# A change to a kernel

A Trainium2 kernel in raw Bass. Each change is traced through the code before it is run; then its result is given, and at the end why.

## The inputs

From the reference program:

~~~python
D_MODEL = 1024
BATCH = 1
SEQ = 256
DEPTH = 1
DEC_BATCH = 8
DEC_SEQ = 16
PAST_LEN = 256
CHUNK = 64
META = 16
HEAD_DIM = 64
MIX_WIDTH = D_MODEL
FOX_WIDTH = MIX_WIDTH // 2
FOX_HEADS = FOX_WIDTH // HEAD_DIM
DIFF_WIDTH = MIX_WIDTH - FOX_WIDTH
DIFF_HEADS = DIFF_WIDTH // (2 * HEAD_DIM)
N_IN = 3 * FOX_WIDTH + FOX_HEADS + 3 * DIFF_WIDTH
SPLITS = [int(i) for i in np.cumsum([FOX_WIDTH, FOX_WIDTH, FOX_WIDTH, FOX_HEADS, DIFF_WIDTH, DIFF_WIDTH, DIFF_WIDTH])[:-1]]
ROPE_THETA = 10000.0
Q_BLOCK = 128
N_EXPERTS = 32
TOP_K = 4
D_FF = D_MODEL
SWIGLU_LIMIT = 7.0
SWIGLU_ALPHA = 1.702
MOE_BLOCK = 128
RMS_EPS = 1e-6
FORGET_BIAS_INIT = 3.0
GAIN_NOISE = 0.01
LAMBDA_STD = 0.1
ROUTER_BIAS_STD = 0.01
BIAS_STD = 0.01
kernel_name = 'fox_diff_hybrid_stream_step'
F32 = jnp.float32
_drawn_inputs = setup_inputs
def setup_inputs(seed: int = 0) -> dict:
    key = jax.random.key(seed)
    ks = iter(jax.random.split(key, 32))
    def normal(shape, scale=1.0):
        return scale * jax.random.normal(next(ks), shape, F32)
    def gain(shape):
        return 1.0 + GAIN_NOISE * normal(shape)
    return {
        'x_prompt': normal((BATCH, SEQ, D_MODEL)),
        'x_sample': normal((DEC_BATCH, DEC_SEQ, D_MODEL)),
        'cache_fox_k': normal((DEPTH, DEC_BATCH, PAST_LEN, FOX_HEADS, HEAD_DIM)),
        'cache_fox_v': normal((DEPTH, DEC_BATCH, PAST_LEN, FOX_HEADS, HEAD_DIM)),
        'cache_fox_logf': jax.nn.log_sigmoid(FORGET_BIAS_INIT + normal((DEPTH, DEC_BATCH, PAST_LEN, FOX_HEADS))),
        'cache_diff_k': normal((DEPTH, DEC_BATCH, PAST_LEN, DIFF_HEADS, 2 * HEAD_DIM)),
        'cache_diff_v': normal((DEPTH, DEC_BATCH, PAST_LEN, DIFF_HEADS, 2 * HEAD_DIM)),
        'meta_tokens': normal((META, D_MODEL)),
        'attn_norm': gain((DEPTH, D_MODEL)),
        'w_in': normal((DEPTH, D_MODEL, N_IN), D_MODEL ** -0.5),
        'b_forget': FORGET_BIAS_INIT + normal((DEPTH, FOX_HEADS), 0.1),
        'fox_q_norm': gain((DEPTH, HEAD_DIM)),
        'fox_k_norm': gain((DEPTH, HEAD_DIM)),
        'diff_q_norm': gain((DEPTH, HEAD_DIM)),
        'diff_k_norm': gain((DEPTH, HEAD_DIM)),
        'lambda_q1': normal((DEPTH, HEAD_DIM), LAMBDA_STD),
        'lambda_k1': normal((DEPTH, HEAD_DIM), LAMBDA_STD),
        'lambda_q2': normal((DEPTH, HEAD_DIM), LAMBDA_STD),
        'lambda_k2': normal((DEPTH, HEAD_DIM), LAMBDA_STD),
        'diff_out_norm': gain((DEPTH, 2 * HEAD_DIM)),
        'w_out': normal((DEPTH, MIX_WIDTH, D_MODEL), MIX_WIDTH ** -0.5),
        'ffn_norm': gain((DEPTH, D_MODEL)),
        'w_router': normal((DEPTH, D_MODEL, N_EXPERTS), D_MODEL ** -0.5),
        'b_router': normal((DEPTH, N_EXPERTS), ROUTER_BIAS_STD),
        'w_gate_up': normal((DEPTH, N_EXPERTS, D_MODEL, 2 * D_FF), D_MODEL ** -0.5),
        'b_gate_up': normal((DEPTH, N_EXPERTS, 2 * D_FF), BIAS_STD),
        'w_down': normal((DEPTH, N_EXPERTS, D_FF, D_MODEL), D_FF ** -0.5),
        'b_down': normal((DEPTH, N_EXPERTS, D_MODEL), BIAS_STD),
    }
def setup_inputs(seed=0):
    import zlib
    import numpy as np
    out = dict(_drawn_inputs(seed))
    spreads = {}
    factors = {'fox_q_norm': 8.0,
     'fox_k_norm': 5.135,
     'diff_k_norm': 3.351,
     'b_gate_up': 8.0,
     'b_down': 8.0}
    for name, (base, spread) in spreads.items():
        noise = np.random.default_rng([zlib.crc32(name.encode()), seed]).standard_normal(out[name].shape)
        drawn = base * np.exp(spread * noise) if base else spread * noise
        out[name] = __import__('jax').numpy.asarray(drawn.astype(out[name].dtype))
    for name, factor in factors.items():
        out[name] = (out[name] * factor).astype(out[name].dtype)
    return out
~~~

## The kernel

This version passes the check below. Parts that the changes do not touch are left out, as marked.

~~~python
import concourse.bass as bass
from concourse import mybir
from contextlib import ExitStack
F32 = mybir.dt.float32
I32 = mybir.dt.int32
U32 = mybir.dt.uint32
ACT = mybir.ActivationFunctionType
ALU = mybir.AluOpType
AX = mybir.AxisListType
D = 1024
META, SEQ, BATCH_D, NEW, PAST = 16, 256, 8, 16, 256
HD = 64
FOX_H, DIFF_H = 8, 4
W = 512
E, TOPK, FF = 32, 4, 1024
P = 128
KC = D // P
EPS = 1e-6
LAM_INIT = 0.8 - 0.6
NEG = -1.0e30
TILES = [(0, META), (META, P), (META + P, P), (META + 2 * P, P)]
NTOK = META + SEQ + P
NKEY_P = META + SEQ
NKEY_S = META + PAST + NEW
SLOTS = 64
PAIRS = E // 2
CHUNKS_OVER = 3 * P // SLOTS - 1
PIECES = 12
RING = 8
SLOT_W = 2048
PIECE_W = 4096
LEAD = 2
Y_BASE = 6
CONSTS = [("ident", 128), ("eye4", 32), ("smask", 16), ("ones", 128), ("iota", 64), ("own", 128), ("maps", 2),
          ("cumul", 130), ("cumul_s", 288), ("offs", 8), ("causal", 128), ("chunk", 128)]
def constants():
# ... lines 37 to 40 left out
    c["eye4"] = np.tile(np.eye(E), (4, 1))
# ... lines 42 to 44 left out
    before = ((i[:, None] < i[None, :]) * 1.0).astype(np.float32)
    c["ones"] = np.ones((P, P))
    c["iota"] = np.tile(np.arange(64.0), (P, 1))
# ... lines 48 to 56 left out
    c["offs"] = np.tile(np.arange(8.0) * SLOTS, (P, 1))
# ... lines 58 to 69 left out
def build(nc, io, out):
    ctx = ExitStack()
    with ctx:
        arena_t = ctx.enter_context(nc.sbuf_tensor("arena", [P, 53200], F32))
        arena = arena_t[:, :]
        psum = ctx.enter_context(nc.psum_tensor("psum", [P, 8 * 512], F32))
        banks = [psum[:, 512 * i:512 * (i + 1)] for i in range(8)]
        def sem(name):
            return ctx.enter_context(nc.semaphore(name))
        def at(off, n):
            return arena[:, off:off + n]
        def at3(off, a, b):
            return at(off, a * b).rearrange("p (a b) -> p a b", a=a)
        def slot(s, n=1):
            return at(s * SLOT_W, n * SLOT_W)
        def piece_slot(s):
            return at(s * PIECE_W, PIECE_W)
        base = RING * PIECE_W
        C = {}
        cur = base
        for name, n in CONSTS:
            C[name] = at(cur, n)
            cur += n
        consts_all = at(base, cur - base)
        bs = C["causal"]
        def take(n):
            nonlocal cur
            cur += n
            return cur - n
        gcol = at(take(20), 20)
        gcol_x = at(take(8), 8)
        lf0 = cur
        lf_cache = at(take(128), 128).rearrange("p (t b h) -> p t b h", t=2, b=8)
        lf_new = at3(take(64), 8, 8)
        lf = at3(take(32), 4, 8)
        w_ff = at3(take(64), 8, 8)
        nb_ff = at(take(2), 2)
        ncs = at(lf0, NKEY_S)
        comb = C["own"]
        b_rt = at(take(32), 32)
        stat = at(take(48), 48)
        nc0 = take(NKEY_P)
        hnT = at3(take(8 * NTOK), 8, NTOK)
        hn0 = cur - 8 * NTOK
        oT = at3(hn0, 8, 3 * P)
        o_rows = at(hn0 + 8 * 3 * P, P)
        a0 = cur
        qT = [at3(a0, 4, SEQ), at3(a0 + 1024, 4, SEQ)]
        kT = [at3(a0 + 2048, 4, NTOK), at3(a0 + 3648, 4, NTOK)]
        qS = [at(a0 + 5248 + 1024 * g, 1024).rearrange("p (j b c) -> p j b c", j=4, b=8) for g in range(2)]
        V = at(a0 + 7296, 2048).rearrange("p (t g n) -> p t g n", t=2, g=2)
        v3 = [at(a0 + 9344 + 1024 * i, 1024).rearrange("p (g n) -> p g n", g=2) for i in range(2)]
        kTc = [at3(a0 + 11392 + 1152 * g, 4, NKEY_S) for g in range(2)]
        probs = [at(a0 + 13696 + 288 * i, 288) for i in range(3)]
        pT = [at3(a0 + 14560 + 384 * i, 3, 128) for i in range(2)]
        assert a0 + 15328 <= 53200
        t0 = a0 + 11392
        sq = at(t0, 512)
        zn = at(t0 + 512, 512)
        zg = at(t0 + 1024, 512)
        zo = [at(t0 + 2048 - 512 * i, 512) for i in range(2)]
        rb = at(t0 + 2560, 512)
        gains = at3(t0 + 3072, 4, HD)
        lamv = at3(t0 + 3328, 4, HD)
        rot = at(t0 + 3584, 256).rearrange("p (t c h) -> p t c h", t=4, c=2)
        ss8 = at3(t0 + 3840, 2, 8)
        vecs = at(a0 + 2048, 128)
        junk = at(t0, 1024)
        xs = [at(14 * SLOT_W + 1024 * t, 1024) for t in range(4)]
        cache = [at((12 + 2 * i) * SLOT_W, 4096).rearrange("p (s t n) -> p s t n", s=4, t=2) for i in range(2)]
        ffv, ffl, nc_p = at(t0 + 2560, NTOK), at(t0 + 1024, NTOK), at(nc0, NKEY_P)
        dsq = at3(a0, 4, SEQ)
        dsq_s = at(a0 + 13696, 512)
        y = at3(a0, 3, D)
        x2n = at3(a0 + 3072, 3, D)
        XT = [at3(a0 + 6144 + 1024 * i, 8, P) for i in range(2)]
        w_rt = at3(a0 + 7168, 8, E)
        XTr = [XT[0], at3(a0 + 8192, 8, P), XT[0]]
        tg, tl, sg, ta = [[at(a0 + 8192 + 512 * j + 256 * i, 256) for i in range(2)] for j in range(4)]
        act = at(a0 + 10240, FF)
        act_rows = act.rearrange("s (q p) -> s p q", q=8)
        actT = at3(a0 + 11264, 8, P)
        rows = at(a0 + 12288, D)
        gT = at(a0 + 13312, 384)
        sel = [at3(a0 + 13696 + 768 * i, 3, P) for i in range(2)]
        selg = [at3(a0 + 13696 + 768 * i + 384, 3, P) for i in range(2)]
        rt = at(a0 + 11264, 512)
        bgu4 = at(hn0, 512)
        bdn2 = at(hn0 + 512, 512)
        RK = at3(lf0, 3, E)
        GT = at3(lf0 + 96, 3, E)
        M = at3(lf0 + 192, 3, E)
        pRK = [at3(hn0 + 2336 + 16 * i, 3, 2) for i in range(2)]
        pG = [at3(hn0 + 2336 + 16 * i + 8, 3, 2) for i in range(2)]
        pO = at(hn0 + 2368, 1)
        OVI = at(hn0 + 2370, 164).bitcast(I32)
        IDX = at(hn0 + 2536, 8).bitcast(U32)
        own_e = [at(hn0 + 2544 + 128 * i, P) for i in range(2)]
        before = at(hn0 + 2800, P)
        ovf = at(hn0 + 2928, 80)
        ovo = at(hn0 + 3008, 80)
        ovm = at(hn0 + 3088, 16)
        junk2 = act
        ident = C["ident"]
        s_const, s_rot, s_small, s_wff = sem("s_const"), sem("s_rot"), sem("s_small"), sem("s_wff")
        s_gx = sem("s_gx")
        s_vec, o_turned, o_copied, h_done = sem("s_vec"), sem("o_turned"), sem("o_copied"), sem("h_done")
        actT_done, actT_a, actT_v, down_done, rows_a, rows_v = [sem(n) for n in
            ("actT_done", "actT_a", "actT_v", "down_done", "rows_a", "rows_v")]
        s_x = [sem(f"s_x{t}") for t in range(4)]
        s_win = [sem(f"s_win{b}") for b in range(6)]
        s_wout = sem("s_wout")
        ring_in = [sem(f"ring_in{i}") for i in range(RING)]
        s_ck, s_cv = [sem("s_ck0"), sem("s_ck1")], [sem("s_cv0"), sem("s_cv1")]
        s_v3 = [sem("s_v3_0"), sem("s_v3_1")]
        s_lfc, s_lfn, s_lfout = sem("s_lfc"), sem("s_lfn"), sem("s_lfout")
        s_store = [sem("s_store0"), sem("s_store1")]
        s_vout = sem("s_vout")
        s_xr, s_wrt, s_bdn, s_bgu = sem("s_xr"), sem("s_wrt"), sem("s_bdn"), sem("s_bgu")
        s_bef, bs_ready = sem("s_bef"), sem("bs_ready")
        gates_ready, selg_ready, h_rc = sem("gates_ready"), sem("selg_ready"), sem("h_rc")
        cum_done, ncs_ready, lfT_done = sem("cum_done"), sem("ncs_ready"), sem("lfT_done")
        s_yout = sem("s_yout")
        v_step, a_step, g_step = sem("v_step"), sem("a_step"), sem("g_step")
        sq_done, ms_done, rt_done, xn_done = sem("sq_done"), sem("ms_done"), sem("rt_done"), sem("xn_done")
        vec_T, gcol_done, xT_done, hnT_a, hnT_v = sem("vec_T"), sem("gcol_done"), sem("xT_done"), sem("hnT_a"), sem("hnT_v")
        z_done, z_sq, z_ms, z_rt, z_read, z_out, z_copied = [sem(n) for n in
            ("z_done", "z_sq", "z_ms", "z_rt", "z_read", "z_out", "z_copied")]
        z_scaled, z_T, zT_copied, ff_done = sem("z_scaled"), sem("z_T"), sem("zT_copied"), sem("ff_done")
        gain_ready, zero_ready, meta_v = sem("gain_ready"), sem("zero_ready"), sem("meta_v")
        lg_v, lg_a, lf_ready, lam_v, lam_a, comb_ready = [sem(n) for n in
            ("lg_v", "lg_a", "lf_ready", "lam_v", "lam_a", "comb_ready")]
        kc_T, kc_v, kc_a, kc_g = sem("kc_T"), sem("kc_v"), sem("kc_a"), sem("kc_g")
        scored, maxed, exped, normed, turned, turn_copied, mixed, mix_copied = [sem(n) for n in
            ("scored", "maxed", "exped", "normed", "turned", "turn_copied", "mixed", "mix_copied")]
        d_sq, d_sum, d_ms, d_rt, d_done = sem("d_sq"), sem("d_sum"), sem("d_ms"), sem("d_rt"), sem("d_done")
        o_done, y_added, h_sq, h_ms, h_rt, h_n = [sem(n) for n in ("o_done", "y_added", "h_sq", "h_ms", "h_rt", "h_n")]
        h_T, hT_a, hT_v, logit_done, top_done, gate_done, route_done = [sem(n) for n in
            ("h_T", "hT_a", "hT_v", "logit_done", "top_done", "gate_done", "route_done")]
        rank_done, table_done = sem("rank_done"), sem("table_done")
        sel_ready, selT_done, selT_copied, xg_done, xg_a, xg_v, piece_done = [sem(n) for n in
            ("sel_ready", "selT_done", "selT_copied", "xg_done", "xg_a", "xg_v", "piece_done")]
        glu_ready, sig_ready, act_ready, scat_done = [sem(n) for n in
            ("glu_ready", "sig_ready", "act_ready", "scat_done")]
        e_step, p_step = sem("e_step"), sem("p_step")
        BLOCKS = [(512, "k", 0), (1024, "v", 0), (2056, "k", 1), (0, "q", 0), (1544, "q", 1), (2568, "v", 1)]
        META_BLOCKS = [0, 1, 2, 5]
        units = [(bi, kind, g, t) for bi, (_, kind, g) in enumerate(BLOCKS[:5]) for t in (1, 2, 3)]
        meta0 = len(units)
        units += [(bi, *BLOCKS[bi][1:], 0) for bi in META_BLOCKS]
        units += [(5, *BLOCKS[5][1:], t) for t in (1, 2, 3)]
        NU = len(units)
        def upto(pred, n):
            return sum(1 for x in units[:n] if pred(x))
        def rows_of(u):
            bi, _, _, t = units[u]
            b = 32 * META_BLOCKS.index(bi) if t == 0 else 0
            return slice(b, b + META) if t == 0 else slice(0, P)
        def wide_before(u):
            return [i for i in range(u) if units[i][3] != 0]
        def z_bank(u):
            return banks[7] if units[u][3] == 0 else banks[4 + len(wide_before(u)) % 2]
        def is_n(x):
            return x[1] != "v"
        def is_o(x):
            return x[1] != "v" or x[3] in (0, 3)
        def is_st(x):
            return is_o(x) and x[1] != "q"
        def free_zo(eng, u, o):
            before = o_before(u, o % 2)
            if before:
                i = before[-1]
                if is_n(units[i]):
                    eng.wait_ge(z_T, upto(is_n, i + 1))
                elif units[i][3] == 0:
                    eng.wait_ge(meta_v, 2 * (units[i][2] + 1))
                if stores_on(u, o % 2):
                    eng.wait_ge(s_store[o % 2], 16 * stores_on(u, o % 2))
        def last_of(bi):
            return max(i for i, x in enumerate(units) if x[0] == bi) + 1
        def o_before(u, parity):
            return [i for i in range(u) if is_o(units[i]) and upto(is_o, i) % 2 == parity]
        def stores_on(u, parity):
            return sum(1 for i in o_before(u, parity) if is_st(units[i]))
        att = []
        for h in range(FOX_H):
            for qt in range(2):
                att.append(dict(where="p", g=0, h=h, qt=qt, nk=META + P * (qt + 1), turn=True))
        for h in range(DIFF_H):
            for qt in range(2):
                for m in range(2):
                    att.append(dict(where="p", g=1, h=h, qt=qt, m=m, nk=META + P * (qt + 1), turn=m == 1))
        for b in range(BATCH_D):
            for g in range(2):
                att.append(dict(where="s", g=g, b=b, nk=NKEY_S, turn=True, s=2 * b + g))
        NA = len(att)
        turns = [i for i, x in enumerate(att) if x["turn"]]
        turn_no = {i: n for n, i in enumerate(turns)}
        s_unit = {x["s"]: i for i, x in enumerate(att) if x["where"] == "s"}
        NT = len(turns)
        def turns_upto(i):
            return sum(1 for x in turns if x <= i)
        def key_tiles(x):
            if x["where"] == "p":
                return [(META + P * j, P, j) for j in range(x["qt"] + 1)] + [(0, META, 2)]
            return [(0, P, 0), (P, P, 1), (PAST, META + NEW, 2)]
        def piece_src(pair, r):
            e = pair * 2 + r % 2
            name, i = ("w_gate_up", r // 2) if r < 8 else ("w_down", (r - 8) // 2)
            rows_ = io[name][0, bass.ds(e, 1)].rearrange("a (p q) n -> p (a q n)", p=P)
            return rows_[:, PIECE_W * i:PIECE_W * (i + 1)]
        def over_slot(r):
            s = (r + LEAD) % RING
            return s, len([x for x in range(PIECES) if (x + LEAD) % RING == s]), r // RING
        block = ctx.enter_context(nc.Block())
        def run_pairs(eng, body):
            with eng.Fori(0, PAIRS // 2 - 1) as it:
                for u in range(2):
                    body(it, u, lambda k, c, u=u: it * (2 * k) + (u * k + c),
                         lambda k, c, u=u: it * (2 * k) + ((u + 1) * k + c))
            it = PAIRS // 2 - 1
            for u in range(2):
                body(it, u, lambda k, c, u=u: (2 * it + u) * k + c,
                     (lambda k, c, u=u: (2 * it + u + 1) * k + c) if u == 0 else None)
        def over_blocks(eng, body):
            total = eng.value_load(OVI[0:1, 160:161], min_val=0, max_val=80)
            with eng.If(total > 0):
                with eng.Fori(0, CHUNKS_OVER) as r:
                    with eng.Fori(0, PAIRS) as p:
                        flag = eng.value_load(OVI[0:1, bass.ds(r * PAIRS + p, 1)], min_val=0, max_val=1)
                        done = eng.value_load(OVI[0:1, bass.ds(r * PAIRS + p + 80, 1)], min_val=0, max_val=80)
                        with eng.If(flag > 0):
                            body(p, r, lambda k, c: done * k + (PAIRS * k + c))
                            eng.nop()
                        eng.nop()
                eng.nop()
            eng.nop()
        @block.sync
        def _(sp):
            sp.dma_start(xs[0][0:META], io["meta_tokens"][:, :]).then_inc(s_x[0], 16)
            for t in range(2):
                sp.dma_start(xs[1 + t], io["x_prompt"][0, P * t:P * (t + 1), :]).then_inc(s_x[1 + t], 16)
            sp.dma_start(xs[3], io["x_sample"].rearrange("b i n -> (b i) n")).then_inc(s_x[3], 16)
            sp.dma_start(consts_all, io["consts"][:, :]).then_inc(s_const, 16)
            for i, (name, n) in enumerate((("attn_norm", 8), ("ffn_norm", 8), ("diff_out_norm", 1))):
                sp.dma_start(vecs[8 * i:8 * i + n], io[name][0].rearrange("(k p) -> k p", p=P)).then_inc(s_vec, 16)
            sp.dma_start(gcol_x, io["ffn_norm"][0].rearrange("(p k) -> p k", p=P)).then_inc(s_gx, 16)
            def load_w_in(bi):
                c0 = BLOCKS[bi][0]
                sp.dma_start(slot(2 * bi, 2).rearrange("p (k n) -> p k n", k=8),
                             io["w_in"][0, :, c0:c0 + W].rearrange("(k p) n -> p k n", p=P)).then_inc(s_win[bi], 16)
            with nc.allow_non_contiguous_dma(reason="eight columns of w_in"):
                sp.dma_start(nb_ff[0:8, 0:1], io["b_forget"][0].rearrange("(h o) -> h o", o=1)).then_inc(s_wff, 16)
                sp.dma_start(w_ff, io["w_in"][0, :, 1536:1544].rearrange("(k p) n -> p k n", p=P)).then_inc(s_wff, 16)
            load_w_in(0)
            for i, name in enumerate(("fox_q_norm", "fox_k_norm", "diff_q_norm", "diff_k_norm")):
                sp.dma_start(gains[:, i], io[name][0].partition_broadcast(P)).then_inc(s_small, 16)
            for i, name in enumerate(("lambda_q1", "lambda_k1", "lambda_q2", "lambda_k2")):
                sp.dma_start(lamv[:, i], io[name][0].partition_broadcast(P)).then_inc(s_small, 16)
            sp.dma_start(rot.rearrange("p t c h -> p (t c h)"), io["rot"][:, :]).then_inc(s_rot, 16)
            sp.dma_start(b_rt, io["b_router"][0].partition_broadcast(P)).then_inc(s_small, 16)
            for bi in range(1, 6):
                load_w_in(bi)
            for t in range(2):
                sp.dma_start(lf_cache[:, t], io["cache_fox_logf"][0, :, P * t:P * (t + 1)].rearrange("b p h -> p b h")
                             ).then_inc(s_lfc, 16)
            def load_cache(b, kv):
                i = b % 2
                for g, name in enumerate(("cache_fox_", "cache_diff_")):
                    sp.dma_start(cache[i][:, 2 * g + "kv".index(kv)],
                                 io[name + kv][0, b].rearrange("(t p) h d -> p t (h d)", p=P)
                                 ).then_inc((s_ck if kv == "k" else s_cv)[i], 16)
            def load_v3(b):
                for g, name in enumerate(("fox_v_s", "diff_v_s")):
                    sp.dma_start(v3[b % 2][META:META + NEW, g], out[name][0, b].rearrange("i h d -> i (h d)")
                                 ).then_inc(s_v3[b % 2], 16)
            load_cache(0, "k")
            load_cache(0, "v")
            for u, (bi, kind, g, t) in enumerate(units):
                r0, n = TILES[t]
                name = ("fox_", "diff_")[g] + kind
                if kind != "q":
                    dst = (out[name + "_p"][0, 0, r0:r0 + n].rearrange("r h d -> r (h d)") if t < 3 else
                           out[name + "_s"][0].rearrange("b i h d -> (b i) (h d)"))
                if kind == "k":
                    sp.wait_ge(z_out, upto(is_n, u + 1))
                    sp.dma_start(dst, zo[upto(is_o, u) % 2][rows_of(u)]).then_inc(s_store[upto(is_o, u) % 2], 16)
                elif kind == "v":
                    sp.wait_ge(z_copied, u + 1 - upto(is_n, u + 1))
                    src = V[:, t - 1, g] if t in (1, 2) else zo[upto(is_o, u) % 2][rows_of(u)]
                    which = s_vout if t in (1, 2) else s_store[upto(is_o, u) % 2]
# ... lines 361 to 382 left out
            for i in range(2):
                sp.wait_ge(s_store[i], 16 * stores_on(NU, i))
            sp.wait_ge(s_vout, 16 * 4)
            sp.wait_ge(meta_v, 4)
# ... lines 387 to 413 left out
            def refill(it, j):
                q = (j + RING) % (2 * PIECES)
                sp.wait_ge(piece_done, it * (2 * PIECES) + (j + 1))
                pair = it * 2 + (2 if j + RING >= 2 * PIECES else 0) + q // PIECES
                s = (q + LEAD) % RING
                sp.dma_start(piece_slot(s), piece_src(pair, q % PIECES)).then_inc(ring_in[s], 16)
# ... lines 420 to 434 left out
            def over(p, r, at_):
                sp.wait_ge(piece_done, at_(PIECES, 0))
                for q in range(PIECES):
                    s, _, use = over_slot(q)
                    if use:
                        sp.wait_ge(piece_done, at_(PIECES, q - RING + 1))
                    sp.dma_start(piece_slot(s), piece_src(p, q)).then_inc(ring_in[s], 16)
                sp.wait_ge(y_added, at_(6, Y_BASE + 6))
                for t in range(2):
                    sp.dma_start(out["y_prompt"][0, P * t:P * (t + 1), :], y[:, t]).then_inc(s_yout, 16)
                sp.dma_start(out["y_sample"].rearrange("b i n -> (b i) n"), y[:, 2]).then_inc(s_yout, 16)
            over_blocks(sp, over)
        @block.gpsimd
        def _(g_):
            steps = [0]
            def link(ins):
                steps[0] += 1
                ins.then_inc(g_step, 1)
                g_.wait_ge(g_step, steps[0])
            for g in range(2):
                nc.gpsimd.memset(at(a0 + 5248 + 1024 * g, 1024), 0.0).then_inc(zero_ready, 1)
            g_.wait_ge(s_rot, 16)
            for u, (bi, kind, g, t) in enumerate(units):
                if kind == "v" or g == 0:
                    continue
# ... lines 460 to 473 left out
                nc.gpsimd.tensor_tensor(ov[:, :, 1], ov[:, :, 1], bv[:, :, 1], ALU.add).then_inc(z_out, 1)
            g_.wait_ge(zT_copied, upto(is_n, NU))
            g_.wait_ge(s_store[1], 16 * stores_on(NU, 1))
            for s in range(2 * BATCH_D):
                b, g = s // 2, s % 2
# ... lines 479 to 494 left out
                def lk(ins):
                    n0[0] += 1
                    ins.then_inc(p_step, 1)
                    g_.wait_ge(p_step, at_(n0[0]))
                    nc.gpsimd.tensor_tensor(stat[:, 42:43], stat[:, 43:44], stat[:, 43:44], ALU.add)
# ... lines 500 to 525 left out
            def over(p, r, at_):
                g_.wait_ge(piece_done, at_(PIECES, 0))
                build_sel(0, p, lambda c: at_(4, c - 32), r)
# ... lines 529 to 531 left out
        def _(ac):
            steps = [0]
            def link(ins):
                steps[0] += 1
                ins.then_inc(a_step, 1)
                ac.wait_ge(a_step, steps[0])
# ... lines 538 to 560 left out
            def zT_evac(u):
                bi, kind, g, t = units[u]
                r0, n = TILES[t]
                m = upto(is_n, u)
# ... lines 565 to 577 left out
            late = []
            for u, (bi, kind, g, t) in enumerate(units):
                n = TILES[t][1]
                rw = rows_of(u)
# ... lines 582 to 608 left out
            def kc_evac(s):
                ac.wait_ge(kc_T, 2 * s + 2)
                if s >= 2:
                    ac.wait_ge(scored, s_unit[s - 2] + 1)
                nc.scalar.activation(kTc[s % 2][:, :, P:2 * P],
                                     banks[5][:, :].rearrange("p (j r) -> p j r", j=4), ACT.Copy).then_inc(kc_a, 1)
            def exps(i):
                x = att[i]
                ac.wait_ge(maxed, i + 1)
                if i >= 3:
                    ac.wait_ge(normed, i - 1)
                    if turns_upto(i - 3):
                        ac.wait_ge(turned, turns_upto(i - 3))
                nc.scalar.activation(probs[i % 3][:, 0:x["nk"]], banks[i % 2][:, 0:x["nk"]], ACT.Exp,
                                     bias=stat[:, 12 + i % 3:13 + i % 3],
                                     accum_out=stat[:, 16 + i % 3:17 + i % 3]).then_inc(exped, 1)
            def turn_evac(i):
                x, e = att[i], turn_no[i]
                ac.wait_ge(turned, e + 1)
                if e >= 2:
                    ac.wait_ge(mixed, e - 1)
                tiles = key_tiles(x)
                w = P
                bank = banks[2 + e % 2][:, 0:384].rearrange("p (j r) -> p j r", j=3)
                nf = len(tiles) - 1
                nr = tiles[-1][1]
                nc.scalar.activation(pT[e % 2][:, 0:nf, 0:w], bank[:, 0:nf, 0:w], ACT.Copy)
                nc.scalar.activation(pT[e % 2][0:nr, 2, 0:w], bank[0:nr, 2, 0:w], ACT.Copy).then_inc(turn_copied, 1)
            assert upto(is_o, NU) % 2 == 0
            ac.wait_ge(s_store[0], 16 * stores_on(NU, 0))
            for i in range(-3, NA + 2):
                if 0 <= i + 3 < NA and att[i + 3]["where"] == "s":
# ... lines 641 to 657 left out
            def square(t):
                ac.wait_ge(y_added, 2 * t + 2)
                link(nc.scalar.activation(junk2, y[:, t], ACT.Square, accum_out=stat[:, 20 + t:21 + t]))
                nc.scalar.activation(stat[:, 40:41], stat[:, 20:21], ACT.Copy).then_inc(h_sq, 1)
            def root(t):
                ac.wait_ge(h_ms, t + 1)
                nc.scalar.activation(stat[:, 24 + t:25 + t], stat[:, 20 + t:21 + t], ACT.Sqrt).then_inc(h_rt, 1)
            def scale(t):
                ac.wait_ge(h_rc, t + 1)
                nc.scalar.activation(x2n[:, t].rearrange("s (k p) -> s p k", k=8), y[:, t].rearrange("s (p k) -> s p k", k=8),
                                     ACT.Copy, scale=stat[:, 24 + t:25 + t]).then_inc(h_n, 1)
            def hT_evac(t):
                ac.wait_ge(h_T, t + 1)
                if t == 2:
                    ac.wait_ge(logit_done, 1)
                for k in range(4):
                    last = nc.scalar.activation(XTr[t][:, k], banks[0][:, P * k:P * (k + 1)], ACT.Copy,
                                                scale=gcol[:, 8 + k:9 + k])
                last.then_inc(hT_a, 1)
            def gates(t):
                ac.wait_ge(top_done, t + 1)
                nc.scalar.activation(rt[:, 64 + 16 * t:68 + 16 * t], rt[:, 16 * t:16 * t + 4], ACT.Exp,
                                     bias=stat[:, 28 + t:29 + t], accum_out=stat[:, 32 + t:33 + t]).then_inc(gate_done, 1)
# ... lines 681 to 695 left out
            def gathered(at_, u):
                ac.wait_ge(xg_done, at_(2, 1))
                for k in range(4):
                    last = nc.scalar.activation(XT[u][:, k], banks[6][:, P * k:P * (k + 1)], ACT.Copy,
                                                scale=gcol_x[:, k:k + 1])
                last.then_inc(xg_a, 1)
            def pair(at_, u, next_at=None):
                for n in range(4):
                    ac.wait_ge(glu_ready, at_(4, n + 1))
                    nc.scalar.activation(sg[n % 2], tg[n % 2], ACT.Sigmoid, scale=1.702).then_inc(sig_ready, 1)
                if next_at:
                    gathered(next_at, 1 - u)
                ac.wait_ge(actT_done, at_(2, 1))
                nc.scalar.activation(actT[:, 0:4], banks[4].rearrange("p (c s) -> p c s", c=4), ACT.Copy).then_inc(actT_a, 1)
                ac.wait_ge(selT_done, at_(1, 1))
                nc.scalar.activation(gT, banks[3][:, 0:384], ACT.Copy).then_inc(selT_copied, 1)
                ac.wait_ge(down_done, at_(1, 1))
                nc.scalar.activation(rows[:, 0:512], banks[0], ACT.Copy).then_inc(rows_a, 1)
# ... lines 714 to 716 left out
            def over(p, r, at_):
                gathered(at_, 0)
                pair(at_, 0)
                ac.wait_ge(s_yout, at_(48, 64 + 48 - 48 * PAIRS))
                nc.scalar.activation(stat[:, 40:41], stat[:, 20:21], ACT.Copy)
            over_blocks(ac, over)
        @block.vector
        def _(ve):
            steps = [0]
            def link(ins):
                steps[0] += 1
                ins.then_inc(v_step, 1)
                ve.wait_ge(v_step, steps[0])
# ... lines 730 to 771 left out
            nc.vector.tensor_scalar(comb, comb, C["maps"][:, 0:1], None, ALU.mult).then_inc(comb_ready, 1)
            for u, (bi, kind, g, t) in enumerate(units):
                if kind == "v":
                    continue
# ... lines 776 to 788 left out
                gi = 2 * g + (kind == "k")
                if m and units[[i for i in range(u) if is_n(units[i])][-1]][2] == 1:
                    ve.wait_ge(z_out, m)
                if g == 0:
# ... lines 793 to 815 left out
            def kc_evac(s):
                ve.wait_ge(kc_T, 2 * s + 1)
                if s >= 2:
                    ve.wait_ge(scored, s_unit[s - 2] + 1)
                nc.vector.tensor_copy(kTc[s % 2][:, :, 0:P],
                                      banks[4][:, :].rearrange("p (j r) -> p j r", j=4)).then_inc(kc_v, 1)
            def maxes(i):
                x = att[i]
                S = banks[i % 2]
# ... lines 825 to 849 left out
            def mix_evac(i):
                x, e = att[i], turn_no[i]
                O = banks[6 + e % 2]
# ... lines 853 to 866 left out
            def o_evac(i):
                x, e = att[i], turn_no[i]
                ve.wait_ge(o_turned, x["s"] + 1)
                cols = slice(SEQ + NEW * x["b"], SEQ + NEW * (x["b"] + 1))
                Ov = banks[6 + e % 2][:, 256:384].rearrange("p (j i q) -> p j i q", j=4, i=2)
                if x["g"] == 0:
                    for i2 in range(2):
                        half = slice(64 * i2, 64 * i2 + 64)
                        ins = nc.vector.tensor_copy(oT[half, 0:4, cols], Ov[half, :, i2, :])
                else:
                    ins = nc.vector.tensor_copy(oT[:, 4:8, cols], Ov[:, :, 0, :])
                ins.then_inc(mix_copied, 1)
# ... lines 879 to 903 left out
            def residual(n):
                t, hf = n // 2, n % 2
                ve.wait_ge(o_done, n + 1)
                cols = slice(512 * hf, 512 * hf + 512)
                nc.vector.tensor_tensor(y[:, t, cols], banks[4 + n % 2], y[:, t, cols], ALU.add).then_inc(y_added, 1)
# ... lines 909 to 918 left out
            def mean(t):
                ve.wait_ge(h_sq, t + 1)
                nc.vector.tensor_scalar(stat[:, 20 + t:21 + t], stat[:, 20 + t:21 + t], 1.0 / D, EPS, ALU.mult, ALU.add
                                        ).then_inc(h_ms, 1)
            def hT_evac(t):
                ve.wait_ge(h_T, t + 1)
                if t == 2:
                    ve.wait_ge(logit_done, 1)
                for k in range(4):
                    last = nc.vector.tensor_scalar(XTr[t][:, 4 + k], banks[1][:, P * k:P * (k + 1)],
                                                   gcol[:, 12 + k:13 + k], None, ALU.mult)
                last.then_inc(hT_v, 1)
            def invert(t):
                ve.wait_ge(h_rt, t + 1)
                nc.vector.reciprocal(stat[:, 24 + t:25 + t], stat[:, 24 + t:25 + t]).then_inc(h_rc, 1)
                ve.wait_ge(h_rc, t + 1)
            def route(t):
                L = rt[:, 128 + 32 * t:160 + 32 * t]
# ... lines 937 to 982 left out
            route(2)
            ve.wait_ge(rank_done, 1)
            nc.vector.scalar_tensor_tensor(out=RK[:, 0], in0=banks[2][:, 0:E], scalar=1.0, in1=M[:, 0],
                                           op0=ALU.add, op1=ALU.mult)
            link(nc.vector.scalar_tensor_tensor(out=RK[:, 1:3], in0=banks[3][:, 0:2 * E].rearrange("p (t e) -> p t e", t=2),
                                                scalar=1.0, in1=M[:, 1:3], op0=ALU.add, op1=ALU.mult))
            nc.vector.tensor_scalar(RK, RK, -1.0, None, ALU.add).then_inc(table_done, 1)
            link(nc.vector.tensor_reduce(ovm[0:1], banks[3][0:1, 2 * E:3 * E].rearrange("p (a b) -> p a b", b=2),
                                         AX.X, ALU.max))
            gate(1)
            gate(2)
            nc.vector.tensor_copy(stat[:, 9:10], stat[:, 8:9]).then_inc(gates_ready, 1)
            def further_blocks():
                for r in range(CHUNKS_OVER):
                    link(nc.vector.tensor_scalar(ovf[0:1, 16 * r:16 * r + 16], ovm[0:1], float(SLOTS * (r + 1)), None,
                                                 ALU.is_gt))
                link(nc.vector.tensor_tensor_scan(ovo[0:1, 0:80], ovf[0:1], ovf[0:1], 0.0, ALU.add, ALU.bypass))
                link(nc.vector.tensor_copy(OVI[0:1, 160:161], ovo[0:1, 79:80]))
                link(nc.vector.tensor_tensor(ovo[0:1, 0:80], ovo[0:1, 0:80], ovf[0:1], ALU.subtract))
                link(nc.vector.tensor_copy(OVI[0:1, 0:80], ovf[0:1]))
                nc.vector.tensor_copy(OVI[0:1, 80:160], ovo[0:1, 0:80]).then_inc(gate_done, 1)
            def gathered(at_, u):
                ve.wait_ge(xg_done, at_(2, 2))
                for k in range(4):
                    last = nc.vector.tensor_scalar(XT[u][:, 4 + k], banks[7][:, P * k:P * (k + 1)],
                                                   gcol_x[:, 4 + k:5 + k], None, ALU.mult)
                last.then_inc(xg_v, 1)
            def pair(at_, u, next_at=None):
                K = 8
                n0 = [0]
                def lk(ins):
                    n0[0] += 1
                    ins.then_inc(e_step, 1)
                    ve.wait_ge(e_step, at_(K, n0[0]))
                def product(n):
                    ve.wait_ge(sig_ready, at_(4, n + 1))
                    nc.vector.tensor_tensor(act_rows[:, 32 * n:32 * (n + 1)],
                                            ta[n % 2].rearrange("s (p q) -> s p q", q=8),
                                            sg[n % 2].rearrange("s (p q) -> s p q", q=8), ALU.mult
                                            ).then_inc(act_ready, 1)
                for n in range(4):
                    if n < 3:
                        ve.wait_ge(h_done, at_(3, n + 1))
                    else:
                        ve.wait_ge(piece_done, at_(PIECES, 8))
                    H = banks[n]
                    nc.vector.tensor_scalar(tg[n % 2], H[:, 0:512:2], 7.0, None, ALU.min).then_inc(glu_ready, 1)
                    lk(nc.vector.tensor_scalar(tl[n % 2], H[:, 1:512:2], 7.0, -7.0, ALU.min, ALU.max))
                    lk(nc.vector.scalar_tensor_tensor(out=ta[n % 2], in0=tl[n % 2], scalar=1.0, in1=tg[n % 2],
                                                      op0=ALU.add, op1=ALU.mult))
                    if n >= 1:
                        product(n - 1)
                product(3)
                assert n0[0] == K
                if next_at:
                    gathered(next_at, 1 - u)
                ve.wait_ge(actT_done, at_(2, 2))
                nc.vector.tensor_copy(actT[:, 4:8], banks[5].rearrange("p (c s) -> p c s", c=4)).then_inc(actT_v, 1)
                ve.wait_ge(piece_done, at_(PIECES, PIECES))
                nc.vector.tensor_copy(rows[:, 512:1024], banks[1]).then_inc(rows_v, 1)
                for n in range(6):
                    t, hf = n // 2, n % 2
                    cols = slice(512 * hf, 512 * hf + 512)
                    ve.wait_ge(scat_done, at_(6, n + 1))
                    nc.vector.tensor_tensor(y[:, t, cols], banks[4 + n % 2], y[:, t, cols], ALU.add).then_inc(y_added, 1)
            ve.wait_ge(s_gx, 16)
            gathered(lambda k, c: c, 0)
            further_blocks()
            run_pairs(ve, lambda it, u, at_, nx: pair(at_, u, nx))
            def over(p, r, at_):
                gathered(at_, 0)
                ve.wait_ge(s_yout, at_(48, 64 - 48 * PAIRS))
                pair(at_, 0)
            over_blocks(ve, over)
        @block.tensor
        def _(pe):
            mm = nc.tensor.matmul
            pe.wait_ge(s_const, 16)
            pe.wait_ge(s_vec, 48)
            nc.tensor.transpose(banks[0][:, 480:497], vecs[0:17], ident[0:17, 0:17]).then_inc(vec_T, 1)
            pe.wait_ge(gcol_done, 1)
            for t in range(4):
                n = TILES[t][1]
                pe.wait_ge(xn_done, t + 1)
                for k in range(8):
                    last = nc.tensor.transpose(banks[2 * t + k // 4][:, P * (k % 4):P * (k % 4) + n],
                                               xs[t][0:n, P * k:P * (k + 1)], ident[0:n, 0:n])
                last.then_inc(xT_done, 1)
            pe.wait_ge(hnT_a, 4)
            pe.wait_ge(hnT_v, 4)
            pe.wait_ge(s_wff, 32)
            for k in range(8):
                last = mm(banks[6][0:8, 0:NTOK], w_ff[:, k], hnT[:, k], start=(k == 0), stop=(k == 7))
            last.then_inc(ff_done, 1)
            def turn_z(u):
                bi, kind, g, t = units[u]
                n = TILES[t][1]
                m = upto(is_n, u)
                pe.wait_ge(z_out, m + 1)
                if m >= 2:
                    pe.wait_ge(zT_copied, m - 1)
                for j in range(4):
                    last = nc.tensor.transpose(banks[2 + m % 2][:, P * j:P * j + n],
                                               zo[upto(is_o, u) % 2][rows_of(u), P * j:P * (j + 1)],
                                               ident[rows_of(u), rows_of(u)])
                last.then_inc(z_T, 1)
            late = []
            for u, (bi, kind, g, t) in enumerate(units):
                r0, n = TILES[t]
                if u == meta0:
                    pe.wait_ge(s_win[5], 16)
                    for k in range(8):
                        for b, block_ in enumerate(META_BLOCKS):
                            wv = slot(2 * block_, 2).rearrange("p (k n) -> p k n", k=8)
                            last = mm(banks[7][32 * b:32 * b + META, :], hnT[:, k, 0:META], wv[:, k],
                                      start=(k == 0), stop=(k == 7))
                            if k == 7:
                                last.then_inc(z_done, 1)
                elif t != 0:
                    if t == 1:
                        pe.wait_ge(s_win[bi], 16)
                    wide = wide_before(u)
                    if len(wide) >= 2:
                        i = wide[-2]
                        if is_n(units[i]):
                            pe.wait_ge(z_read, upto(is_n, i + 1))
                        else:
                            pe.wait_ge(z_copied, i + 1 - upto(is_n, i + 1))
                    wv = slot(2 * bi, 2).rearrange("p (k n) -> p k n", k=8)
                    for k in range(8):
                        last = mm(z_bank(u), hnT[:, k, r0:r0 + n], wv[:, k], start=(k == 0), stop=(k == 7))
                    last.then_inc(z_done, 1)
                if kind != "v":
                    late.append(u)
                if u == 1:
                    pe.wait_ge(lf_ready, 1)
                    for t_ in range(4):
                        a, b = TILES[t_]
                        last = nc.tensor.transpose(banks[6][0:b, 448 + 8 * t_:456 + 8 * t_], ffl[0:8, a:a + b], ident[0:8, 0:8])
                    last.then_inc(lfT_done, 1)
                newest = u - 1 if u < meta0 else -1 if u < meta0 + 4 else meta0 if u < NU - 1 else u
                while late and late[0] <= newest:
                    turn_z(late.pop(0))
            while late:
                turn_z(late.pop(0))
            pe.wait_ge(zT_copied, upto(is_n, NU))
            pe.wait_ge(lf_ready, 3)
            pe.wait_ge(comb_ready, 1)
            def turn_cache(s):
                b, g = s // 2, s % 2
                pe.wait_ge(s_ck[b % 2], 32 * (b // 2 + 1))
                if s >= 1:
                    pe.wait_ge(kc_v, s)
                    pe.wait_ge(kc_a, s)
                else:
                    pe.wait_ge(ncs_ready, 1)
                    pe.wait_ge(s_store[1], 16 * stores_on(NU, 1))
                h = s - 6
                if 0 <= h < DIFF_H:
                    pe.wait_ge(d_ms, h + 1)
                for t in range(2):
                    for j in range(4):
                        last = nc.tensor.transpose(banks[4 + t][:, P * j:P * (j + 1)],
                                                   cache[b % 2][:, 2 * g, t, P * j:P * (j + 1)], ident)
                    last.then_inc(kc_T, 1)
            def scores(i):
                x = att[i]
                S = banks[i % 2]
                if i >= 2:
                    pe.wait_ge(exped, i - 1)
                nk = x["nk"]
                g = x["g"]
                if x["where"] == "p":
                    q0 = P * x["qt"]
                    if g == 0:
                        h = x["h"]
                        half, j = 64 * (h % 2), h // 2
                        mm(S[:, 0:nk], ident[0:8, h:h + 1].to_broadcast([8, P]), nc_p[0:8, 0:nk],
                           start=True, stop=False, skip_group_check=True)
                    else:
                        half, j = 64 * x["m"], x["h"]
                    last = mm(S[:, 0:nk], qT[g][half:half + 64, j, q0:q0 + P], kT[g][half:half + 64, j, 0:nk],
                              start=(g == 1), stop=True, skip_group_check=True)
                else:
                    b, s = x["b"], x["s"]
                    pe.wait_ge(kc_v, s + 1)
                    pe.wait_ge(kc_a, s + 1)
                    pe.wait_ge(kc_g, s + 1)
                    if g == 0:
                        pe.wait_ge(bs_ready, b + 1)
                        mm(S[:, 0:nk], bs[0:64], ncs[0:64], start=True, stop=False, skip_group_check=True)
                    for j in range(4):
                        last = mm(S[32 * j:32 * j + 32, 0:nk], qS[g][:, j, b, :], kTc[g][:, j, :],
                                  start=(g == 1), stop=True, skip_group_check=True)
                last.then_inc(scored, 1)
            def turn_probs(i):
                x, e = att[i], turn_no[i]
                pe.wait_ge(normed, i + 1)
                if e >= 2:
                    pe.wait_ge(turn_copied, e - 1)
                pr = probs[i % 3]
                joined = (x["where"], x["g"]) == ("s", 1)
                for c, n, place in key_tiles(x):
                    cols = pr[:, c:c + n]
                    dst = banks[2 + e % 2][0:n, P * place:P * (place + 1)]
                    if joined:
                        last = mm(dst, cols, comb, start=True, stop=True)
                    else:
                        last = nc.tensor.transpose(dst, cols, ident)
                last.then_inc(turned, 1)
            def mix(i):
                x, e = att[i], turn_no[i]
                pe.wait_ge(turn_copied, e + 1)
                if e >= 2:
                    pe.wait_ge(mix_copied, e - 1)
                O, pt, g = banks[6 + e % 2], pT[e % 2], x["g"]
                tiles = key_tiles(x)
                if x["where"] == "p":
                    h = x["h"]
                    if e == 0:
                        pe.wait_ge(meta_v, 4)
                    if e == 2 * FOX_H:
                        pe.wait_ge(z_copied, NU - upto(is_n, NU))
                    dst = O[64 * (h % 2):64 * (h % 2) + 64, 0:P] if g == 0 else O[:, 0:P]
                    vc = slice(HD * h, HD * h + HD) if g == 0 else slice(2 * HD * h, 2 * HD * (h + 1))
                    for n_, (c, n, place) in enumerate(tiles):
                        v = V[:, place, g, vc] if place < 2 else v3[0][0:META, g, vc]
                        last = mm(dst, v, pt[0:n, place], start=(n_ == 0), stop=(n_ == len(tiles) - 1))
                else:
                    b = x["b"]
                    pe.wait_ge(s_cv[b % 2], 32 * (b // 2 + 1))
                    pe.wait_ge(s_v3[b % 2], 32 * (b // 2 + 1))
                    for n_, (c, n, place) in enumerate(tiles):
                        for j in range(4):
                            vc = slice(P * j, P * (j + 1))
                            v = cache[b % 2][:, 2 * g + 1, place, vc] if place < 2 else v3[b % 2][0:n, g, vc]
                            last = mm(O[32 * j:32 * j + 32, 0:P], pt[0:n, place, 32 * j:32 * j + 32], v,
                                      start=(n_ == 0), stop=(n_ == len(tiles) - 1))
                last.then_inc(mixed, 1)
            def turn_out(i):
                x, e = att[i], turn_no[i]
                pe.wait_ge(o_copied, x["s"] + 1)
                nc.tensor.transpose(banks[6 + e % 2][:, 256:384], o_rows, ident).then_inc(o_turned, 1)
            def cum_cached():
                pe.wait_ge(z_copied, NU - upto(is_n, NU))
                pe.wait_ge(s_lfc, 32)
                pe.wait_ge(s_lfn, 16)
                R = banks[4][0:64]
                mm(R[:, 0:NKEY_S], lf_new[0:META + NEW].rearrange("p b h -> p (b h)"), C["cumul_s"][0:META + NEW, :],
                   start=True, stop=False, skip_group_check=True)
                for t in range(2):
                    w = lf_cache[:, t].rearrange("p b h -> p (b h)")
                    mm(R[:, P * t:P * (t + 1)], w, C["cumul"][:, 0:P], start=False, stop=False, skip_group_check=True)
                    later = C["cumul"][:, P:P + 1]
                    if t == 0:
                        mm(R[:, P:PAST], w, later.to_broadcast([P, P]), start=False, stop=False, skip_group_check=True)
                    last = mm(R[:, PAST + META:NKEY_S], w, later.to_broadcast([P, NEW]), start=False, stop=(t == 1),
                              skip_group_check=True)
                last.then_inc(cum_done, 1)
            def project_out(n):
                t, hf = n // 2, n % 2
                if n >= 2:
                    pe.wait_ge(y_added, n - 1)
                for k in range(8):
                    wv = slot(k // 2).rearrange("p (k n) -> p k n", k=2)
                    last = mm(banks[4 + n % 2], oT[:, k, P * t:P * (t + 1)], wv[:, k % 2, 512 * hf:512 * hf + 512],
                              start=(k == 0), stop=(k == 7))
                last.then_inc(o_done, 1)
            for i in range(-3, NA + 2):
                if i == -1:
                    cum_cached()
                if 0 <= i + 3 < NA and att[i + 3]["where"] == "s":
                    turn_cache(att[i + 3]["s"])
                if 0 <= i + 2 < NA:
                    scores(i + 2)
                if 0 <= i < NA and att[i]["turn"]:
                    turn_probs(i)
                if 0 <= i - 1 < NA and att[i - 1]["turn"]:
                    mix(i - 1)
                if 0 <= i - 2 < NA and att[i - 2]["where"] == "s":
                    turn_out(i - 2)
# ... lines 1264 to 1274 left out
            def turn_rows(t):
                pe.wait_ge(y_added, 2 * t + 2)
                if t >= 1:
                    pe.wait_ge(hT_a, t)
                    pe.wait_ge(hT_v, t)
                for k in range(8):
                    last = nc.tensor.transpose(banks[k // 4][:, P * (k % 4):P * (k % 4 + 1)],
                                               y[:, t, P * k:P * (k + 1)], ident)
                last.then_inc(h_T, 1)
            def logits(t):
                pe.wait_ge(hT_a, t + 1)
                pe.wait_ge(hT_v, t + 1)
                pe.wait_ge(s_wrt, 16)
                for k in range(8):
                    last = mm(banks[(2, 6, 7)[t]][:, 0:32], XTr[t][:, k], w_rt[:, k], start=(k == 0), stop=(k == 7))
                last.then_inc(logit_done, 1)
# ... lines 1291 to 1304 left out
            R = banks[3]
# ... lines 1306 to 1316 left out
            def gather(at_, u):
                pe.wait_ge(sel_ready, at_(1, 1))
                for k in range(8):
                    for t in range(3):
                        last = mm(banks[6 + k // 4][:, P * (k % 4):P * (k % 4 + 1)], x2n[:, t, P * k:P * (k + 1)],
                                  sel[u][:, t], start=(t == 0), stop=(t == 2))
                    if k % 4 == 3:
                        last.then_inc(xg_done, 1)
# ... lines 1325 to 1387 left out
            def main(it, u, at_, nx):
                def arrived(r):
                    q = PIECES * u + r
                    s = (q + LEAD) % RING
                    pe.wait_ge(ring_in[s], it * (16 * 3) + 16 * (q // RING + 1))
                    return s
                pair(at_, u, arrived, nx)
# ... lines 1395 to 1397 left out
            def over(p, r_, at_):
                def arrived(r):
                    s, uses, use = over_slot(r)
                    before_ = 16 * PAIRS * PIECES // RING
                    pe.wait_ge(ring_in[s], at_(16 * uses, before_ + 16 * (use + 1) - PAIRS * 16 * uses))
                    return s
                pe.wait_ge(y_added, at_(6, Y_BASE))
                gather(at_, 0)
                pair(at_, 0, arrived)
            pe.wait_ge(gate_done, 4)
            over_blocks(pe, over)
_INS = ["x_prompt", "x_sample", "cache_fox_k", "cache_fox_v", "cache_fox_logf", "cache_diff_k", "cache_diff_v",
# ... lines 1410 to 1412 left out
_OUTS = [("y_prompt", (1, 256, 1024)), ("y_sample", (8, 16, 1024)),
# ... lines 1414 to 1417 left out
def kernel(**inputs):
# ... lines 1419 to 1423 left out
    consts, rot, before = constants()
    for name, a in [(n, inputs[n]) for n in _INS] + [("consts", consts), ("rot", rot), ("before", before)]:
        a = np.ascontiguousarray(a)
        arrays[f"in_{name}"] = a
        io[name] = nc.dram_tensor(f"in_{name}", a.shape, mybir.dt.from_np(a.dtype), kind="ExternalInput").ap()
    for name, shape in _OUTS:
        out[name] = nc.dram_tensor(f"out_{name}", shape, F32, kind="ExternalOutput").ap()
# ... lines 1431 to 1434 left out
~~~

## The check

Each version is built for the chip and then run in the instruction-level simulator with its race detector on. The run must end, and the outputs must be finite and agree with the reference within bounds. A version can fail by a data race, a semaphore race, a deadlock, NaN or inf, wrong values, a read of memory that it has not written, or a refusal by the build. The simulator fills memory that was never written with NaN and refuses most reads of bytes that still belong to an earlier tile.

## Change 1, to the kernel above

~~~diff
--- before.py
+++ after.py
@@ -217,7 +217,7 @@
         units = [(bi, kind, g, t) for bi, (_, kind, g) in enumerate(BLOCKS[:5]) for t in (1, 2, 3)]
         meta0 = len(units)
         units += [(bi, *BLOCKS[bi][1:], 0) for bi in META_BLOCKS]
-        units += [(5, *BLOCKS[5][1:], t) for t in (1, 2, 3)]
+        units += [(5, *BLOCKS[5][1:], t) for t in (3, 1, 2)]
         NU = len(units)
         def upto(pred, n):
             return sum(1 for x in units[:n] if pred(x))
@@ -1120,7 +1120,7 @@
                         a, b = TILES[t_]
                         last = nc.tensor.transpose(banks[6][0:b, 448 + 8 * t_:456 + 8 * t_], ffl[0:8, a:a + b], ident[0:8, 0:8])
                     last.then_inc(lfT_done, 1)
-                newest = u - 1 if u < meta0 else -1 if u < meta0 + 4 else meta0 if u < NU - 1 else u
+                newest = u - 1 if u < meta0 else -1 if u < meta0 + 4 else meta0 if u < NU - 2 else u
                 while late and late[0] <= newest:
                     turn_z(late.pop(0))
             while late:
~~~

### Trace

1. The diff, hunk by hunk.
- Hunk 1 alters the last three entries of `units`: block 5 (`v`, g=1) runs tiles 3, 1, 2 instead of 1, 2, 3. It touches `zo`, `V`, z banks 4/5, `z_done`, `z_copied`, `s_store`, `s_vout`.
- Hunk 2 alters `newest` on the tensor queue: `u < NU - 1` becomes `u < NU - 2`. It touches `turn_z`, `z_T`, banks 2/3.

2. Numbering. Units 0–14 are the wide units of blocks 0–4, so `meta0` = 15. Units 15–18 are the meta units k0, v0, k1, v1. Units 19, 20, 21 are now v1 with t = 3, 1, 2, and NU = 22. The `is_n` units before 19 number 14: u0–2, 6–14, 15 and 17.

3. Does the `zo` parity shift? The `is_o` units are 0, 1, 2, 5, 6–14, 15–18, then one block-5 tile. That tile has index 17 both at old u=21 and new u=19, so it uses `zo[1]` either way. The total is 18, and `assert upto(is_o, NU) % 2 == 0` holds. `stores_on(NU, i)` is unchanged.

4. Is the weight wait lost, since `if t == 1:` now fires at u=20 rather than u=19? At u == 15 the same queue already did `pe.wait_ge(s_win[5], 16)`, so block 5 has landed before u=19.

5. Z banks. `wide_before` gives 15, 16, 17 for u=19–21, hence banks 5, 4, 5. At u=19 `wide[-2]` is 13 and the wait is `z_read` >= 11. At u=20 it is 14, needing `z_read` >= 12. At u=21 it is 19, needing `z_copied` >= 20 - 14 = 6. The v units up to 19 are 3, 4, 5, 16, 18, 19, so 6 names exactly the copy of u=19.

6. What frees `zo[1]` for u=19? `free_zo` looks at the previous index of parity 1, index 15, which is u=17. It is normalised, so the wait is `z_T` >= 14, the transpose of u=17, plus `s_store[1]` for the stores issued before it. Could this close a cycle, with u=21 waiting for the copy of u=19?

7. The late list by hand. After u=14 it holds 14; units 15 and 17 join. At u=19 `newest` is 15, so 14 and 15 are turned. At u=20 the condition 20 < 20 is false, `newest` = 20, and 17 is turned before u=21's matmul. Under the old expression 17 would be turned only after u=21, whose wait needs the copy that needs that turn. Hunk 2 removes this cycle.

8. Can `turn_z(17)` itself proceed? With m = 13 it needs `z_out` >= 14 and `zT_copied` >= 12, the evacuation of u=14. The turn of 14 is issued at u=19 and needs none of the copy of u=19. The scalar queue must evacuate 14, and finish the square and root of u=17, before blocking on the copy of u=19. Those scalar lines are left out, so that placement is not settled. Nothing printed puts the evacuation of 14 after that copy.

9. Bank 3 takes `turn_z(17)`, as before; `zT_copied` >= 12 covers its previous occupant, u=14. The matmul of u=21 writes bank 5, which is a different bank.

10. SP stores. The u=19 store waits `z_copied` >= 20 - 14 = 6 and reads `zo[1]` at all 128 rows into `diff_v_s`. Units 20 and 21 wait 7 and 8 and read `V[:, 0, 1]` and `V[:, 1, 1]`. Increments remain one store on `s_store[1]` and two on `s_vout`, so 16 * 4 still matches. The store of u=17 precedes u=19's on SP, so the `s_store[1]` wait in `free_zo` is fed.

11. Readers of V. `mix` for g=1 waits for `z_copied` = 22 - 14 = 8 at e = 16, and `cum_cached` waits the same before reusing bank 4. Both count all eight copies irrespective of tile order. The overlay of `zo[1]` by `kTc[1]` stays behind the full `s_store[1]` waits on gpsimd and tensor.

12. Weighing. No data or semaphore count moves out of step. The riskiest access is the earlier copy into `zo[1]` at u=19, and the line that closes it is the new `newest`, which issues the turn of 17 before u=21. The residual risk is a hang if the unprinted scalar order evacuates 14 after that copy. The printed lines forecast a pass.

Verdict before the run: it passes the check (chance of passing: 68 in 100).

### Result

The version passed the check. It also gave the right result on a Trainium2 chip.

## Why change 1 passed

A near version deadlocked:

~~~text
DeadlockException: Deadlock detected!
simulate(): machine quiescent with 49 timeline(s) still parked — deadlock:
  core 0 I-1211: parked on SemWait { wait: SyncWait { sync_type: semaphore, id: 179, ant_name: Some("z_T"), wait_mode: sem_ge_imm, wait_value: Some(14), wait_reg: None }, receive_overhead_ns: 4 }
  core 0 I-136: parked on SemWait { wait: SyncWait { sync_type: semaphore, id: 177, ant_name: Some("z_copied"), wait_mode: sem_ge_imm, wait_value: Some(6), wait_reg: None }, receive_overhead_ns: 0 }
[cut]
~~~

From that version to this one:

~~~diff
--- before.py
+++ after.py
@@ -1121,5 +1121,5 @@
                         last = nc.tensor.transpose(banks[6][0:b, 448 + 8 * t_:456 + 8 * t_], ffl[0:8, a:a + b], ident[0:8, 0:8])
                     last.then_inc(lfT_done, 1)
-                newest = u - 1 if u < meta0 else -1 if u < meta0 + 4 else meta0 if u < NU - 1 else u
+                newest = u - 1 if u < meta0 else -1 if u < meta0 + 4 else meta0 if u < NU - 2 else u
                 while late and late[0] <= newest:
                     turn_z(late.pop(0))
~~~

The riskiest point is the `zo[1]` copy now made at u=19. `free_zo` takes the previous parity-1 unit, 17, and waits `z_T` for `upto(is_n, 18)` = 14, the turn of 17. On the tensor queue, u=21's matmul waits `z_copied` >= 6, and the sixth copy is that of u=19. So the turn of 17 must be issued before u=21.

`meta0 if u < NU - 2 else u` does this. With NU = 22, u=20 gives `newest` = 20, and `turn_z(17)` follows u=20's matmul. The near version's `u < NU - 1` keeps `newest` at 15 for u=20, which leaves 17 to be turned after u=21: copy waits for turn, turn sits behind a matmul that waits for the copy.

The message fits this cycle: I-1211 is parked on `z_T` at 14, likely the copy of u=19, and I-136 parked on `z_copied` at 6. The latter may be the SP store of u=19 rather than the matmul, since both wait for 6; the list is cut. The rule comes from the code: a queue passes no wait to reach a later instruction that would satisfy it.

The trace in hindsight. The forecast was right. Step 7 decided it: it ran `newest` at u=19 and u=20 under both expressions and named the cycle that the near version met, with step 5's `z_copied` >= 6 and step 6's `z_T` >= 14 matching the message. Step 8 rested on left-out scalar lines; its doubt, whether 14 is evacuated before that engine blocks on u=19's copy, is settled by the completed run, which the chip run also supports.

To carry over. When work units are reordered so that a staging buffer is reused earlier, find the unit whose release the new copy waits for, and check that its releasing instruction is issued before any instruction on the same queue that waits for that copy.
